# A change to a kernel

A Trainium2 kernel in Tile. Each change is traced through the code before it is run; then its result is given, and at the end why.

## The inputs

From the reference program:

~~~python
D_MODEL = 1024
BATCH = 1
SEQ = 2048
DEPTH = 2
N_EVEN = (DEPTH + 1) // 2
N_ODD = DEPTH // 2
NSA_HEADS = 8
NSA_KV_HEADS = 2
NSA_GROUP = NSA_HEADS // NSA_KV_HEADS
NSA_HEAD_DIM = 64
NSA_WIDTH = NSA_HEADS * NSA_HEAD_DIM
NSA_KV_WIDTH = NSA_KV_HEADS * NSA_HEAD_DIM
CMP_BLOCK = 32
CMP_STRIDE = 16
SLC_BLOCK = 64
SLC_TOPK = 8
WINDOW = 512
Q_BLOCK = 128
FORCE_BONUS = 1e4
NEG_INF = -1e30
SGU_GROUPS = 8
SGU_GROUP_DIM = 64
SGU_WIDTH = SGU_GROUPS * SGU_GROUP_DIM
SGU_CHUNK = 128
CONV_WIDTH = D_MODEL
CONV_KERNEL = 31
RMS_EPS = 1e-6
LN_EPS = 1e-5
EVEN_SPLIT_SIZES = (NSA_WIDTH, NSA_KV_WIDTH, NSA_KV_WIDTH, NSA_KV_WIDTH, NSA_KV_WIDTH,
                    NSA_KV_WIDTH, NSA_KV_WIDTH, 3 * NSA_HEADS, NSA_WIDTH,
                    SGU_WIDTH, SGU_WIDTH, SGU_WIDTH)
EVEN_IN_WIDTH = sum(EVEN_SPLIT_SIZES)
EVEN_MIX_WIDTH = NSA_WIDTH + SGU_WIDTH
kernel_name = "nsa_sgu_conformer_hybrid"
_first_inputs = setup_inputs
_narrow_inputs = setup_inputs
~~~

The reference program's inputs, by name, type and shape:

~~~text
x: float32 [1, 2048, 1024]
norm_pre: float32 [2, 1024]
norm_post: float32 [2, 1024]
even_w_in: float32 [1, 1024, 3352]
even_cmp_k_pe: float32 [1, 32, 64]
even_cmp_k_w1: float32 [1, 2048, 64]
even_cmp_k_w2: float32 [1, 64, 64]
even_cmp_v_pe: float32 [1, 32, 64]
even_cmp_v_w1: float32 [1, 2048, 64]
even_cmp_v_w2: float32 [1, 64, 64]
even_sgu_ln_g: float32 [1, 512]
even_sgu_ln_b: float32 [1, 512]
even_sgu_w: float32 [1, 8, 128, 128]
even_sgu_b: float32 [1, 8, 128]
even_w_out: float32 [1, 1024, 1024]
odd_w_in: float32 [1, 1024, 3072]
odd_dw_w: float32 [1, 31, 1024]
odd_dw_b: float32 [1, 1024]
odd_ln_g: float32 [1, 1024]
odd_ln_b: float32 [1, 1024]
odd_w_out: float32 [1, 1024, 1024]
~~~

## The kernel

This version passes the check below. Parts that the changes do not touch are left out, as marked.

~~~python
from contextlib import ExitStack
import concourse.bass as bass
import concourse.tile as tile
from concourse import mybir
from concourse.masks import make_identity
from concourse._compat import with_exitstack
F32 = mybir.dt.float32
F32R = mybir.dt.float32r
I32 = mybir.dt.int32
BF16 = mybir.dt.bfloat16
AF = mybir.ActivationFunctionType
ALU = mybir.AluOpType
AX = mybir.AxisListType
PSUM = bass.MemoryType.PSUM
DRAM = bass.MemoryType.DRAM
P = 128
S = 2048
D = 1024
KT = D // P
NT = S // P
HALF = 1024
NEG = -1e30
LOWEST = -3e38
PICKED = 1e30
TAPS = 31
RMS_EPS = 1e-6
LN_EPS = 1e-5
C_Q, C_KC, C_VC, C_KS, C_VS, C_KW, C_VW, C_G, C_ZA, C_U, C_V, C_ZB = (
    0, 512, 640, 768, 896, 1024, 1152, 1280, 1304, 1816, 2328, 2840)
def merge(a, na, b, nb):
    ia = ib = 0
    while a is not None or b is not None:
        if b is None or (a is not None and ia * nb <= ib * na):
            if next(a, merge) is merge:
                a = None
            ia += 1
        else:
            if next(b, merge) is merge:
                b = None
            ib += 1
class Trunk:
    def __init__(self, ctx, tc, args):
        self.tc, self.nc, self.a, self.ctx = tc, tc.nc, args, ctx
        self.n = 0
        self.turns = 0
    def name(self, s):
        self.n += 1
        return f"{s}_{self.n}"
    def pool(self, ctx, name, bufs=1, space=None):
        kw = {} if space is None else {"space": space}
        return ctx.enter_context(self.tc.tile_pool(name=name, bufs=bufs, **kw))
    def tile(self, pool, shape, dt, tag, bufs=None):
        kw = {} if bufs is None else {"bufs": bufs}
        return pool.tile(shape, dt, name=self.name(tag), tag=tag, **kw)
    def split(self, hi, lo, src, hi_eng, lo_eng):
        if hi_eng is self.nc.scalar:
            self.nc.scalar.copy(hi, src)
        else:
            hi_eng.tensor_copy(hi, src)
        lo_eng.tensor_tensor(lo, src, hi.bitcast(F32), ALU.subtract)
    def rstd(self, pool, out, mean_sq, eps):
        v = self.nc.vector
        shape = list(out.shape)
        x = self.tile(pool, shape, F32, "rs_x", 2)
        i = self.tile(pool, shape, I32, "rs_i", 2)
        t = self.tile(pool, shape, F32, "rs_t", 2)
        v.tensor_scalar(x, mean_sq, eps, None, ALU.add)
        v.tensor_scalar(i, x.bitcast(I32), 1, None, ALU.logical_shift_right)
        v.tensor_scalar(out.bitcast(I32), i, -1, 0x5F3759DF, ALU.mult, ALU.add)
        v.tensor_scalar(x, x, -0.5, None, ALU.mult)
        for _ in range(3):
            v.tensor_tensor(t, out, out, ALU.mult)
            v.tensor_tensor(t, t, x, ALU.mult)
            v.scalar_tensor_tensor(out, t, 1.5, out, ALU.add, ALU.mult)
    def load_w(self, pool, pieces):
        nc = self.nc
        n = sum(p.shape[1] for p in pieces)
        raw = self.tile(pool, [P, KT, n], F32, "wraw", 1)
# ... lines 79 to 83 left out
        hi = self.tile(pool, [P, KT, n], F32R, "whi")
        lo = self.tile(pool, [P, KT, n], F32R, "wlo")
        self.split(hi, lo, raw, nc.scalar, nc.gpsimd)
        return hi, lo
    def dense_T(self, w, c0, hs):
# ... lines 89 to 91 left out
        for hhi, hlo in hs:
            o = self.tile(self.ps, [P, 512], F32, "A")
            for k in range(KT):
                wk = slice(c0, c0 + P)
                nc.tensor.matmul(o, whi[:, k, wk], hhi[:, k], start=(k == 0), stop=False)
                nc.tensor.matmul(o, whi[:, k, wk], hlo[:, k], start=False, stop=False)
                nc.tensor.matmul(o, wlo[:, k, wk], hhi[:, k], start=False, stop=(k == KT - 1))
            outs.append(o)
        return outs
    def dense_N(self, out, h, t0, w, c0, n):
        nc = self.nc
        whi, wlo = w
        hhi, hlo = h
        for k in range(KT):
            nc.tensor.matmul(out, hhi[:, k, t0:t0 + P], whi[:, k, c0:c0 + n],
                             start=(k == 0), stop=False)
            nc.tensor.matmul(out, hhi[:, k, t0:t0 + P], wlo[:, k, c0:c0 + n],
                             start=False, stop=False)
            nc.tensor.matmul(out, hlo[:, k, t0:t0 + P], whi[:, k, c0:c0 + n],
                             start=False, stop=(k == KT - 1))
    def load_rows(self, pool, rows, tags=None, tag="xin", bufs=4):
        xs = []
        for j, r in enumerate(rows):
            if tags is None:
                x = self.tile(pool, [P, D], F32, tag, bufs)
            else:
                if j % 2 == 0:
                    pair = self.tile(pool, [P, 2, D], F32, tags[j // 2])
                x = pair[:, j % 2]
            self.nc.sync.dma_start(x, r)
            xs.append(x)
        return xs
    def normed_T(self, pool, xs, g, bufs, tags=("hhi", "hlo")):
        nc = self.nc
        hhi = self.tile(pool, [P, KT, 512], F32R, tags[0], bufs)
        hlo = self.tile(pool, [P, KT, 512], F32R, tags[1], bufs)
        ss = self.tile(pool, [P, 4], F32, "nss", 2)
        rs = self.tile(pool, [P, 4], F32, "nrs", 2)
        for j, x in enumerate(xs):
            junk = self.tile(pool, [P, D], BF16, "junk")
            nc.scalar.activation(junk, x, AF.Square, scale=1.0 / 32, accum_out=ss[:, j:j + 1])
        self.rstd(pool, rs, ss, RMS_EPS)
        for j, x in enumerate(xs):
            nc.vector.tensor_scalar(x, x, rs[:, j:j + 1], None, ALU.mult)
        for k in range(KT):
            pt = self.tile(self.ps, [P, 512], F32, "T", 2)
            for j in range(4):
                nc.tensor.transpose(pt[:, P * j:P * j + P], xs[j][:, P * k:P * k + P], self.ident)
            nc.scalar.activation(hhi[:, k], pt, AF.Copy, scale=g[:, k:k + 1])
            nc.vector.scalar_tensor_tensor(hlo[:, k], pt, g[:, k:k + 1], hhi[:, k].bitcast(F32),
                                           ALU.mult, ALU.subtract)
        return hhi, hlo
    def setup(self):
        nc, a = self.nc, self.a
        c = self.c = self.pool(self.ctx, "const")
        dr = self.dr = self.pool(self.ctx, "spill", 1, DRAM)
        self.q_d = dr.tile([2, 512, S], F32, name="q_d", tag="q_d")
        self.ksw_d = dr.tile([2, 256, S], F32, name="ksw_d", tag="ksw_d")
        self.vsw_d = dr.tile([S, 4, P], F32, name="vsw_d", tag="vsw_d")
        self.kvc_d = dr.tile([256, S], F32, name="kvc_d", tag="kvc_d")
        self.za_d = dr.tile([512, S], F32, name="za_d", tag="za_d")
        self.ab_d = dr.tile([D, S], F32, name="ab_d", tag="ab_d")
        self.x1_d = dr.tile([S, D], F32, name="x1_d", tag="x1_d")
        self.y_d = dr.tile([D, 8, 256], F32, name="y_d", tag="y_d")
        self.yc_d = dr.tile([D, 8, 256], F32, name="yc_d", tag="yc_d")
        self.z_d = dr.tile([D, 8, 256], F32, name="z_d", tag="z_d")
        self.dwr_d = dr.tile([D, 47], F32, name="dwr_d", tag="dwr_d")
        self.same = c.tile([P, 16], F32, name="same", tag="same")
        self.ident = c.tile([P, P], F32, name="ident", tag="ident")
        make_identity(nc, self.ident)
        nc.vector.tensor_reduce(self.same, self.ident.rearrange("q (j c) -> q c j", c=16), AX.X, ALU.add)
        self.gpre = c.tile([P, 2, KT], F32, name="gpre", tag="gpre")
    def load_gpre(self):
        for l in range(2):
            self.nc.sync.dma_start(self.gpre[:, l], self.a["norm_pre"][l].rearrange("(k p) -> p k", p=P))
    def setup_sgu(self, pool):
        nc, a = self.nc, self.a
        wn = self.tile(pool, [P, D], F32, "xin", 4).rearrange("p (g j) -> p g j", g=8)
# ... lines 170 to 172 left out
        self.sw_hi = pool.tile([P, 8, P], F32R, name="sw_hi", tag="sw_hi")
        self.sw_lo = pool.tile([P, 8, P], F32R, name="sw_lo", tag="sw_lo")
        for q in range(2):
            pt = self.tile(self.ps, [P, 512], F32, "T", 2)
# ... lines 177 to 180 left out
        self.sb = pool.tile([P, 8], F32, name="sb", tag="sb")
        nc.sync.dma_start(self.sb, a["even_sgu_b"][0].rearrange("g i -> i g"))
        self.sg = pool.tile([P, 2, 512], F32, name="sg", tag="sg")
# ... lines 184 to 186 left out
    def project(self, half):
        nc, a = self.nc, self.a
        W = a["even_w_in"][0]
# ... lines 190 to 192 left out
        rows = lambda s: [a["x"][0, r:r + P, :] for r in range(s, s + 512, P)]
# ... lines 194 to 201 left out
        def plain_T(w, c0, dst):
            for c, o in enumerate(self.dense_T(w, c0, hs)):
                st = self.tile(hp, [P, 512], F32, "stage", 4)
                nc.scalar.copy(st, o)
                nc.sync.dma_start(dst[:, t0 + 512 * c:t0 + 512 * c + 512], st)
        def split_T(w, c0, dst, f, scale):
            for c, o in enumerate(self.dense_T(w, c0, hs)):
                hi = self.tile(hp, [P, 512], F32R, "sthi", 2)
                lo = self.tile(hp, [P, 512], F32R, "stlo", 2)
                s = slice(t0 + 512 * c, t0 + 512 * c + 512)
                nc.scalar.mul(hi, o, scale)
                nc.vector.scalar_tensor_tensor(lo, o, scale, hi.bitcast(F32), ALU.mult, ALU.subtract)
                nc.sync.dma_start(dst[0, f:f + P, s], hi.bitcast(F32))
                nc.sync.dma_start(dst[1, f:f + P, s], lo.bitcast(F32))
        gvs = [self.tile(hp, [P, 4, 512], F32, "gv", 2) for _ in range(2)]
        wv.append(self.load_w(self.wp, [col(C_V + 256, 256)]))
        for i, w in enumerate(wv):
            for t in range(8):
                o = self.tile(self.ps, [P, 512], F32, "A")
# ... lines 221 to 227 left out
        for c in range(2):
            vhi = self.tile(hp, [P, 4, 512], F32R, "vhi")
            vlo = self.tile(hp, [P, 4, 512], F32R, "vlo")
            mv = self.tile(hp, [P, 4, 2], F32, "bmv", 2)
            rs = self.tile(hp, [P, 4], F32, "brs", 2)
            for t in range(4):
                st = self.tile(hp, [P, 6], F32, "bst", 2)
# ... lines 235 to 248 left out
            for g in range(8):
                o = self.tile(self.ps, [P, 512], F32, "A")
# ... lines 251 to 257 left out
        for t in range(8):
            o = self.tile(self.ps, [P, 512], F32, "A")
            self.dense_N(o[:, :280], hs[t // 4], P * (t % 4), w, 0, 280)
            kt = half * 8 + t
            st = self.tile(hp, [P, 4, P], F32R, "vstage", 2)
# ... lines 263 to 274 left out
        for i in range(4):
# ... lines 276 to 279 left out
            for c, o in enumerate(self.dense_T(wu, P * (i % 2), hs)):
                st = self.tile(hp, [P, 512], F32, "stage", 4)
                nc.scalar.activation(st, o, AF.Gelu_apprx_tanh)
                gu.append(st)
            for c, o in enumerate(self.dense_T(wz, P * (i % 2), hs)):
                st = gu[c]
                th = self.tile(hp, [P, 512], F32, "th", 2)
# ... lines 287 to 289 left out
                pt = self.tile(self.ps, [P, 512], F32, "T", 2)
# ... lines 291 to 296 left out
        for i in range(2):
            w = self.load_w(self.wp, [col(C_ZA + 256 * i, 256)])
            for j in range(2):
                f = 256 * i + P * j
                for c, o in enumerate(self.dense_T(w, P * j, hs)):
                    st = self.tile(hp, [P, 512], F32, "stage", 4)
                    th = self.tile(hp, [P, 512], F32, "th", 2)
# ... lines 304 to 307 left out
    def compress(self, pool):
# ... lines 309 to 312 left out
        w1s = self.tile(pool, [P, 2, 8, P], F32, "vlo")
        nc.gpsimd.memset(w1s, 0.0)
        for ty, nm in enumerate(("k", "v")):
            w2 = self.tile(pool, [P, P], F32, "w2")
            nc.gpsimd.memset(w2, 0.0)
            pe = self.tile(pool, [P, 32], F32, "pe")
# ... lines 319 to 322 left out
            o = self.tile(self.ps, [P, 512], F32, "A")
            src = self.tile(pool, [P, S], F32, "vhi")
            nc.sync.dma_start(src, self.kvc_d[P * ty:P * ty + P, :])
            w1d = a[f"even_cmp_{nm}_w1"][0].rearrange("(l d) e -> d l e", d=64)
            for l in range(32):
# ... lines 328 to 332 left out
                blk = self.tile(pool, [P, P], F32, "blk", 3)
                nc.vector.tensor_scalar(blk[:, :nb], src[:, l:l + 16 * nb - 15:16], pe[:, l:l + 1], None, ALU.add)
                nc.tensor.matmul(o[:, :nb], w1[:, l % 8], blk[:, :nb], start=(l == 0), stop=(l == 31))
            hs = self.tile(pool, [P, P], F32, "hs")
            th = self.tile(pool, [P, P], F32, "cth")
# ... lines 338 to 340 left out
            o2 = self.tile(self.ps, [P, 512], F32, "A")
# ... lines 342 to 354 left out
    def attention_consts(self, c):
        nc = self.nc
        self.winm = c.tile([P, 640], F32, name="winm", tag="winm")
# ... lines 358 to 362 left out
        self.cmpm = c.tile([P, 248], F32, name="cmpm", tag="cmpm")
# ... lines 364 to 367 left out
        self.rowok = c.tile([P, 1], F32, name="rowok", tag="rowok")
# ... lines 369 to 371 left out
        self.bonus = c.tile([P, NT, 32], F32, name="bonus", tag="bonus")
# ... lines 373 to 381 left out
    def load_q(self, qt):
        nc, ap = self.nc, self.ap_
        hi = self.tile(ap, [P, 8, P], F32R, "qhi", 3)
        lo = self.tile(ap, [P, 4, P], F32R, "qlo", 3)
        src = self.q_d[:, :, P * qt:P * qt + P].rearrange("y (h d) t -> y d h t", d=64)
        for g in range(2):
            r = slice(64 * g, 64 * g + 64)
            nc.sync.dma_start(hi[r].bitcast(F32), src[0])
            nc.sync.dma_start(lo[r].bitcast(F32), src[1, :, 4 * g:4 * g + 4])
        return hi, lo
    def load_kv(self, c):
        nc = self.nc
        s = slice(512 * c, 512 * c + 512)
        src = self.ksw_d[:, :, s].rearrange("x (y g d) t -> x g d y t", g=2, d=64)
        for g in range(2):
            r, q = slice(64 * g, 64 * g + 64), slice(64 - 64 * g, 128 - 64 * g)
            nc.sync.dma_start(self.K[r, :, g, s].bitcast(F32), src[0, g])
            nc.sync.dma_start(self.K[q, :, g, s].bitcast(F32), src[1, g])
        nc.sync.dma_start(self.V[:, 4 * c:4 * c + 4].bitcast(F32),
                          self.vsw_d[s].rearrange("(k p) y d -> p k y d", p=P))
    def scores(self, out, q, g, r, K, ks):
        nc = self.nc
        hi, lo = q
        rows = slice(64 * g, 64 * g + 64)
        nc.tensor.matmul(out, hi[:, 4 * g + r, :], K[:, g, ks], start=True, stop=False)
        nc.tensor.matmul(out, lo[rows, r, :], K[rows, g, ks], start=False, stop=True)
    def ttr(self, out, in0, mask, acc):
        self.nc.vector.tensor_tensor_reduce(out=out, in0=in0, in1=mask, scale=1.0, scalar=LOWEST,
                                            op0=ALU.add, op1=ALU.max, accum_out=acc)
    def stage_c(self, qt, g, q):
        nc, ap = self.nc, self.ap_
        Pc = self.tile(ap, [P, 4, P], F32, "Pc", 4)
        mx = self.tile(ap, [P, 4], F32, "cmx", 2)
        sm = self.tile(ap, [P, 4], F32, "csm", 2)
        o = self.tile(self.ps, [P, 4, P], F32, "A", 3)
# ... lines 417 to 429 left out
        if qt >= 4:
            pad = self.tile(ap, [P, 132], F32, "pad", 2)
            tmp = self.tile(ap, [P, P], F32, "ctmp", 2)
            imp = self.tile(ap, [P, 32], F32, "imp", 2)
            half = self.tile(ap, [P, 33], F32, "half", 2)
            top = self.tile(ap, [P, 8], F32, "top", 2)
            bm = self.tile(ap, [P, 32], F32, "bm", 4)
# ... lines 437 to 456 left out
    def stage_s(self, qt, g, pair, q, bm, out):
        nc, ap = self.nc, self.ap_
        mx = self.tile(ap, [P, 2, 2, 5], F32, "smx", 3)
        sm = self.tile(ap, [P, 2, 2], F32, "ssm", 3)
        nm = self.tile(ap, [P, 2, 2], F32, "nm", 3)
# ... lines 462 to 465 left out
        Ps = [self.tile(ap, [P, S], F32, "Ps", 4) for _ in range(2)]
        Pw = [self.tile(ap, [P, 640], F32, "Pw", 4) for _ in range(2)]
        out.append((Ps, Pw))
        for r in range(2):
# ... lines 470 to 472 left out
            for i, s in enumerate(range(w0, end, step)):
                o = self.tile(self.ps, [P, 512], F32, "A", 3)
# ... lines 475 to 480 left out
            for s in range(0, end, 512):
                e = min(s + 512, end)
                o = self.tile(self.ps, [P, 512], F32, "A", 3)
# ... lines 484 to 510 left out
    def stage_v(self, qt, g, pair, Pc, Ps, Pw):
        nc, ap = self.nc, self.ap_
        w0 = max(0, qt - 4)
        items = [([Pc[:, 2 * pair + r] for r in range(2)], self.Vc[:, g])]
        for k in range(w0, qt + 1):
            items.append(([Pw[r][:, P * (k - w0):P * (k - w0) + P] for r in range(2)], self.V[:, k, 2 + g]))
        for k in range(qt + 1):
            items.append(([Ps[r][:, P * k:P * k + P] for r in range(2)], self.V[:, k, g]))
        O = self.tile(self.ps, [P, 256], F32, "O", 1)
        def turn(i):
            two = items[i:i + 2]
            n = 256 * len(two)
            pt = self.tile(self.ps, [P, 512], F32, "T", 4)
            for j, (ps, _) in enumerate(two):
                for r in range(2):
                    c = 256 * j + P * r
                    nc.tensor.transpose(pt[:, c:c + P], ps[r], self.ident)
            hi = self.tile(ap, [P, 512], F32R, "pth", 5)
            lo = self.tile(ap, [P, 512], F32R, "ptl", 5)
            self.turns += 1
            if self.turns % 5:
                self.split(hi[:, :n], lo[:, :n], pt[:, :n], nc.scalar, nc.vector)
            else:
                raw = self.tile(ap, [P, 512], F32, "ptr", 2)
                nc.scalar.copy(raw[:, :n], pt[:, :n])
                nc.scalar.copy(hi[:, :n], pt[:, :n])
                nc.gpsimd.tensor_tensor(lo[:, :n], raw[:, :n], hi[:, :n].bitcast(F32), ALU.subtract)
            return hi, lo
        LAG = 6
        ready = {}
        for i in range(0, len(items) + LAG, 2):
            if i < len(items):
                ready[i] = turn(i)
            i -= LAG
            if i >= 0:
                hi, lo = ready.pop(i)
                for j, (_, v) in enumerate(items[i:i + 2]):
                    c = slice(256 * j, 256 * j + 256)
                    nc.tensor.matmul(O, v, hi[:, c], start=(i + j == 0), stop=False)
                    nc.tensor.matmul(O, v, lo[:, c], start=False, stop=(i + j == len(items) - 1))
            yield
        f = 256 * g + P * pair
        hd = lambda t: t.rearrange("(h d) t -> d h t", d=64)
        t = self.tile(ap, [64, 256], F32, "osum", 2)
        nc.scalar.copy(t, O[64:128, :])
        nc.vector.tensor_tensor(t, O[0:64, :], t, ALU.add)
        nc.sync.dma_start(hd(self.ab_d[f:f + P, P * qt:P * qt + P]), t.rearrange("d (h t) -> d h t", t=P))
        yield
    def attention(self):
        order = [*range(NT)]
        units = [(qt, g, p) for qt in order for g in range(2) for p in range(2)]
        q, c, loaded = {}, {}, [0]
        def front(i):
            if i >= len(units):
                return
            qt, g, p = units[i]
            if p == 0:
                if g == 0:
                    while loaded[0] <= qt // 4:
                        self.load_kv(loaded[0])
                        loaded[0] += 1
                    q[qt] = self.load_q(qt)
                c[qt, g] = self.stage_c(qt, g, q[qt])
        front(0)
        front(2)
        prev = None
        for i, (qt, g, p) in enumerate(units):
            if p == 0:
                front(i + 4)
            out = []
            n_s = 2 * (1 + (2 if qt >= 4 else 1) + (qt + 4) // 4)
            s = self.stage_s(qt, g, p, q[qt], c[qt, g][1], out)
            if prev is None:
                for _ in s:
                    pass
            else:
                pq = prev[0]
                n_v = (1 + pq + 1 + min(pq, 4) + 1 + 1) // 2 + 3
                merge(s, n_s, self.stage_v(*prev), n_v)
            prev = (qt, g, p, c[qt, g][0], *out[0])
        for _ in self.stage_v(*prev):
            pass
    def wout_pieces(self, W, raws, places):
        nc = self.nc
        w = {}
        for i in range(4):
            n, h = divmod(i, 2)
            raw = self.tile(*raws[i][:1], [P, 4, 512], F32, raws[i][1])
            nc.sync.dma_start(raw, W[512 * h:512 * h + 512, 512 * n:512 * n + 512]
                              .rearrange("(k p) n -> p k n", p=P))
            w[n, h] = [self.tile(pool, [P, 4, 512], F32R, tag) for pool, tag in places[i]]
            self.split(*w[n, h], raw, nc.scalar, nc.gpsimd)
        return w
    def out_project(self, lhs, w, gpost, scale, resid, write):
        nc, pool = self.nc, self.lp
        x = self.tile(pool, [P, D], F32, "x", 5)
        nc.sync.dma_start(x, resid)
        ss = self.tile(pool, [P, 2], F32, "oss", 2)
        rs = self.tile(pool, [P, 1], F32, "ors", 2)
        junk = self.tile(pool, [P, D], BF16, "junk")
        t = self.tile(pool, [P, D], F32, "yn")
        hhi, hlo = lhs
        ys = []
        for n in range(2):
            y = self.tile(self.ps, [P, 512], F32, "A")
            for k in range(KT):
                wh, wl = (part[:, k % 4] for part in w[n, k // 4])
                nc.tensor.matmul(y, hhi[:, k], wh, start=(k == 0), stop=False)
                nc.tensor.matmul(y, hhi[:, k], wl, start=False, stop=False)
                nc.tensor.matmul(y, hlo[:, k], wh, start=False, stop=(k == KT - 1))
            nc.scalar.activation(junk[:, 512 * n:512 * n + 512], y, AF.Square, scale=scale / 32,
                                 accum_out=ss[:, n:n + 1])
            ys.append(y)
        nc.vector.tensor_tensor(ss[:, 0:1], ss[:, 0:1], ss[:, 1:2], ALU.add)
        self.rstd(pool, rs, ss[:, 0:1], RMS_EPS)
        for n, y in enumerate(ys):
            c = slice(512 * n, 512 * n + 512)
            nc.vector.scalar_tensor_tensor(t[:, c], y, rs, gpost[:, c], ALU.mult, ALU.mult)
        nc.gpsimd.tensor_tensor(x, x, t, ALU.add)
        nc.sync.dma_start(write, x)
        return x
    def load_gpost(self, l, scale):
        g = self.tile(self.lp, [P, D], F32, "gpost")
        self.nc.sync.dma_start(g, self.a["norm_post"][l:l + 1, :].to_broadcast([P, D]))
        if scale != 1.0:
            self.nc.vector.tensor_scalar(g, g, scale, None, ALU.mult)
        return g
    def chunk_tags(self, c):
        return f"h{2 * c}", f"h{2 * c + 1}"
    def out1(self, inner):
        nc, a, lp = self.nc, self.a, self.lp
        w = self.wout_pieces(a["even_w_out"][0], [(lp, f"h{i}") for i in range(4)],
                             [[(inner, f"w{i}h"), (inner, f"w{i}l")] for i in range(4)])
        gpost = self.load_gpost(0, 1.0)
        hs, xs = [], []
        for i in range(NT):
            s = P * i
            raw = self.tile(lp, [P, 12, P], F32, ("wraw", "whiA", "wloA")[(i + 2) % 3])
            nc.sync.dma_start(raw[:, 0:8], self.ab_d[:, s:s + P].rearrange("(k p) t -> p k t", p=P))
            nc.sync.dma_start(raw[:, 8:12], self.za_d[:, s:s + P].rearrange("(k p) t -> p k t", p=P))
            nc.vector.tensor_tensor(raw[:, 0:4], raw[:, 0:4], raw[:, 8:12], ALU.mult)
            lhs = [self.tile(lp, [P, KT, P], F32R, "b4", 5) for _ in range(2)]
            self.split(*lhs, raw[:, 0:8], nc.scalar, nc.vector)
            if i in (4, 8):
                tags = self.chunk_tags(len(hs))
                norm = xs
                xs = []
            else:
                norm = None
            xs.append(self.out_project(lhs, w, gpost, 1.0, a["x"][0, s:s + P, :], self.x1_d[s:s + P, :]))
            if norm:
                hs.append(self.normed_T(lp, norm, self.gpre[:, 1], 1, tags))
        return hs
    def layer1_in(self, inner, half, hs, conv=None):
        nc, a, pool = self.nc, self.a, self.lp
        W = a["odd_w_in"][0]
        m0 = half * P
        by_phase = lambda t, c: t[:, :, 64 * c:64 * c + 64].rearrange("q p m -> q m p")
        flat = lambda t: t.rearrange("q (m p) -> q m p", p=8)
        self.piece = getattr(self, "piece", 0)
        def load(pieces):
            i, self.piece = self.piece, self.piece + 1
            raw = self.tile(pool, [P, KT, 256], F32, "wraw")
            o = 0
            for p in pieces:
                w = p.shape[1]
                nc.sync.dma_start(raw[:, :, o:o + w], p.rearrange("(k p) n -> p k n", p=P))
                o += w
            where, tag = ((pool, "A"), (inner, "B"))[i % 2]
            hi = self.tile(where, [P, KT, 256], F32R, "whi" + tag)
            lo = self.tile(where, [P, KT, 256], F32R, "wlo" + tag)
            self.split(hi, lo, raw, nc.scalar, nc.gpsimd)
            return hi, lo
        def gated(k):
            w = load([W[:, i * D + P * k:i * D + P * k + P] for i in range(2)])
            yt = self.tile(pool, [P, 8, P], F32, "b4", 5)
            th = self.tile(pool, [P, 2, 512], F32, "b4", 5)
            for c, o in enumerate(self.dense_T(w, P, hs)):
                nc.scalar.activation(th[:, c], o, AF.Tanh, scale=0.5)
            for c, o in enumerate(self.dense_T(w, 0, hs)):
                nc.vector.scalar_tensor_tensor(by_phase(yt, c), flat(th[:, c]), 1.0, flat(o),
                                               ALU.add, ALU.mult)
            nc.sync.dma_start(self.y_d[P * k:P * k + P, :, m0:m0 + P], yt)
        def zgate(k):
            w = load([W[:, 2 * D + P * k:2 * D + P * k + 256]])
            st = [self.tile(pool, [P, 8, P], F32, "b4", 5) for _ in range(2)]
            for c in range(2):
                th = self.tile(pool, [P, 2, 512], F32, "b4", 5)
                for j in range(2):
                    o, = self.dense_T(w, P * j, hs[c:c + 1])
                    nc.scalar.activation(th[:, j], o, AF.Tanh, scale=0.5)
                    nc.vector.scalar_tensor_tensor(by_phase(st[j], c), flat(th[:, j]), 1.0, flat(o),
                                                   ALU.add, ALU.mult)
            for j in range(2):
                nc.sync.dma_start(self.z_d[P * (k + j):P * (k + j) + P, :, m0:m0 + P], st[j])
        for k in range(KT):
            gated(k)
            if conv and k:
                conv(k - 1)
        zgate(0)
        if conv:
            conv(KT - 1)
        yield
        for k in range(2, KT, 2):
            zgate(k)
            yield
    def load_hs(self):
        return [self.normed_T(self.lp, self.load_rows(self.lp, [self.x1_d[r:r + P, :] for r in range(s, s + 512, P)],
                                                      tag="x", bufs=5),
                              self.gpre[:, 1], 1, self.chunk_tags(c))
                for c, s in enumerate((HALF, HALF + 512))]
    def conv_setup(self, c):
        nc, a = self.nc, self.a
        nq = 47
        dwn = self.tile(c, [P, D], F32, "xin", 4)[:TAPS]
        nc.sync.dma_start(dwn, a["odd_dw_w"][0])
        rev = self.tile(c, [TAPS, nq], F32, "rev")
# ... lines 728 to 730 left out
        dwr = self.tile(c, [P, KT, nq], F32, "dwr")
        for k in range(KT):
            o = self.tile(self.ps, [P, 512], F32, "A")
# ... lines 734 to 736 left out
    def conv_bias(self, pool, tmp):
        nc = self.nc
        b = self.tile(tmp, [P, KT], F32, "cb_in")
        nc.sync.dma_start(b, self.a["odd_dw_b"][0].rearrange("(k p) -> p k", p=P))
        out = self.tile(pool, [P, 8, KT], F32, "cb")
        o = self.tile(self.ps, [P, 512], F32, "A")
        for g in range(8):
            sel = self.tile(tmp, [P, 8, 16], F32, "cb_sel", 2)
            nc.vector.tensor_copy(sel, self.ident[:, None, 16 * g:16 * g + 16].to_broadcast([P, 8, 16]))
            nc.tensor.matmul(o[:, 8 * g:8 * g + 8], sel.rearrange("q p c -> q (p c)"), b, start=True, stop=True)
        nc.scalar.copy(out.rearrange("q g k -> q (g k)"), o[:, :64])
        self.cb = out
    def conv(self, pool, k):
        nc = self.nc
        nq = 47
        wt = self.tile(pool, [P, 8, 40], F32, "wt")
        for p in range(8):
            nc.sync.dma_start(wt[16 * p:16 * p + 16], self.dwr_d[P * k:P * k + P, 7 - p:nq - p]
                              .rearrange("(g c) q -> c g q", c=16))
        wh = self.tile(pool, [P, 8, 40], F32R, "wh", 2)
        wl = self.tile(pool, [P, 8, 40], F32R, "wl", 2)
        self.split(wh, wl, wt, nc.vector, nc.vector)
        cols = lambda t, g: t[:, g].bitcast(F32)[:, :, None].to_broadcast([P, 40, 16])
        chan = self.same[:, None, :].to_broadcast([P, 40, 16])
        shape = lambda t: t.rearrange("q j (x c) -> q (j x) c", c=16)
        by_row = lambda d, p: d[P * k:P * k + P, p, :].rearrange("(g c) m -> c g m", c=16)
        raw = self.tile(pool, [P, 8, 260], F32, "yraw")
        nc.gpsimd.memset(raw[:, :, 0:4], 0.0)
        for p in range(8):
            nc.sync.dma_start(raw[16 * p:16 * p + 16, :, 4:], by_row(self.y_d, p))
        hi = self.tile(pool, [P, 8, 260], F32R, "yhi")
        lo = self.tile(pool, [P, 8, 260], F32R, "ylo")
        for g2 in range(0, 8, 2):
            s2 = slice(g2, g2 + 2)
            self.split(hi[:, s2], lo[:, s2], raw[:, s2], nc.scalar, nc.vector)
            o = self.tile(self.ps, [P, 2, 256], F32, "A")
            for i in range(2):
                g = g2 + i
                ch = self.tile(pool, [P, 5, P], F32R, "ch", 2)
                cl = self.tile(pool, [P, 5, P], F32R, "cl", 2)
                nc.vector.tensor_tensor(shape(ch), cols(wh, g), chan, ALU.mult)
                nc.vector.tensor_tensor(shape(cl), cols(wl, g), chan, ALU.mult)
                n = 0
                for j in range(5):
                    s = slice(4 - j, 260 - j)
                    for w, y in ((ch, hi), (ch, lo), (cl, hi)):
                        nc.tensor.matmul(o[:, i], w[:, j], y[:, g, s], start=(n == 0), stop=(n == 14))
                        n += 1
                nc.scalar.activation(raw[:, g, 4:], o[:, i], AF.Identity, bias=self.cb[:, g, k:k + 1])
        for p in range(8):
            nc.sync.dma_start(by_row(self.yc_d, p), raw[16 * p:16 * p + 16, :, 4:])
    def layer1_consts(self):
        nc, a, pool = self.nc, self.a, self.lp
        cv = self.tile(pool, [P, 2, KT], F32, "cv")
        for i, nm in enumerate(("odd_ln_g", "odd_ln_b")):
            nc.sync.dma_start(cv[:, i], a[nm][0].rearrange("(k p) -> p k", p=P))
        self.hcv = self.tile(pool, [P, 2, KT], F32, "hcv")
        nc.vector.tensor_scalar(self.hcv, cv, 0.5, None, ALU.mult)
        self.mean1 = self.tile(pool, [P, P], F32, "mean1")
        nc.gpsimd.memset(self.mean1, 1.0 / D)
    def chunk2(self, d, c, q):
        h, p = c // 4, 2 * (c % 4)
        return d[512 * q:512 * q + 512, p:p + 2, P * h:P * h + P].rearrange("(k c) p m -> c k p m", c=P)
    def gated_norm(self, c):
        nc, pool = self.nc, self.lp
        v = nc.vector
        b4 = lambda: self.tile(pool, [P, 4, 256], F32, "b4", 5)
        wide = lambda t: t[:, None, :].to_broadcast([P, 4, 256])
        Y = [self.tile(pool, [P, 4, 256], F32, "x", 5) for _ in range(2)]
        for q in range(2):
            for i in range(4):
                h, p = c // 4, 2 * (c % 4)
                r = P * (4 * q + i)
                nc.sync.dma_start(Y[q][:, i].rearrange("c (p m) -> c p m", p=2),
                                  self.yc_d[r:r + P, p:p + 2, P * h:P * h + P])
        def mean(s):
            v.tensor_tensor(s[:, 0:2], s[:, 0:2], s[:, 2:4], ALU.add)
            v.tensor_tensor(s[:, 0], s[:, 0], s[:, 1], ALU.add)
            o = self.tile(self.ps, [P, 512], F32, "T", 2)
            nc.tensor.matmul(o[:, :256], self.mean1, s[:, 0], start=True, stop=True)
            return o[:, :256]
        s = b4()
        v.tensor_tensor(s, Y[0], Y[1], ALU.add)
        m = mean(s)
        sq = []
        for y in Y:
            v.tensor_tensor(y, y, wide(m), ALU.subtract)
            sq.append(b4())
            nc.scalar.activation(sq[-1], y, AF.Square)
        nc.gpsimd.tensor_tensor(sq[0], sq[0], sq[1], ALU.add)
        var = mean(sq[0])
        rs = self.tile(self.w2, [P, 256], F32, "lrs", 2)
        v.tensor_scalar(rs, var, LN_EPS, None, ALU.add)
        v.reciprocal(rs, rs)
        nc.scalar.sqrt(rs, rs)
        for q, y in enumerate(Y):
            z = b4()
            for i in range(4):
                h, p = c // 4, 2 * (c % 4)
                r = P * (4 * q + i)
                nc.sync.dma_start(z[:, i].rearrange("c (p m) -> c p m", p=2),
                                  self.z_d[r:r + P, p:p + 2, P * h:P * h + P])
            v.tensor_tensor(y, y, wide(rs), ALU.mult)
            for i in range(4):
                k = 4 * q + i
                nc.gpsimd.tensor_scalar(y[:, i], y[:, i], self.hcv[:, 0, k:k + 1], self.hcv[:, 1, k:k + 1],
                                        ALU.mult, ALU.add)
            t = b4()
            nc.scalar.activation(t, y, AF.Tanh)
            v.scalar_tensor_tensor(y, t, 1.0, y, ALU.add, ALU.mult)
            v.tensor_tensor(y, y, z, ALU.mult)
        return Y
    def gated_split(self, c, Y):
        nc = self.nc
        hi, lo = (self.tile(self.lp, [P, KT, 256], F32R, t) for t in self.chunk_tags(c % 2))
        for q, y in enumerate(Y):
            s = slice(4 * q, 4 * q + 4)
            self.split(hi[:, s], lo[:, s], y, nc.scalar, nc.vector)
        return hi, lo
    def out2(self, c, lhs, w, gpost):
        rows = lambda d: d.rearrange("(m p) d -> p m d", p=8)
        for i in range(2):
            h, p = c // 4, 2 * (c % 4) + i
            tok = lambda d: rows(d)[p, P * h:P * h + P, :]
            ts = slice(P * i, P * i + P)
            self.out_project([t[:, :, ts] for t in lhs], w, gpost, 0.5, tok(self.x1_d), tok(self.a["out"][0]))
    def tail(self):
        with ExitStack() as ctx:
            self.ps = self.pool(ctx, "ps2", 6, PSUM)
            lp = self.lp = self.pool(ctx, "late")
            with ExitStack() as c1:
                hs = self.out1(self.pool(c1, "o1"))
            inner = self.pool(ctx, "l1")
            self.layer1_consts()
            with ExitStack() as c2:
                self.conv_bias(lp, self.pool(c2, "cbs"))
            for _ in self.layer1_in(inner, 0, hs):
                pass
            c2 = ctx.enter_context(ExitStack())
            cp = self.pool(c2, "conv")
            z = self.layer1_in(inner, 1, self.load_hs(), lambda k: self.conv(cp, k))
            next(z)
            c2.close()
            wp = self.w2 = self.pool(ctx, "w2")
            next(z)
            Y = [self.gated_norm(0)]
            next(z)
            places = [[(wp, f"w{i}h"), (wp, f"w{i}l")] for i in range(3)] + [[(lp, "whiA"), (lp, "wloA")]]
            w = self.wout_pieces(self.a["odd_w_out"][0], [(lp, "wraw")] * 4, places)
            gpost = self.load_gpost(1, 0.5)
            Y.append(self.gated_norm(1))
            next(z)
            n = 8
            lhs = self.gated_split(0, Y[0])
            for c in range(n):
                if c + 1 < n:
                    nxt = self.gated_split(c + 1, Y[c + 1])
                if c + 2 < n:
                    Y.append(self.gated_norm(c + 2))
                self.out2(c, lhs, w, gpost)
                lhs = nxt
    def run(self):
        self.setup()
        mid = self.ctx.enter_context(ExitStack())
        c = self.pool(mid, "mid")
        self.Kc = c.tile([P, 2, P], F32R, name="Kc", tag="Kc")
        self.Vc = c.tile([P, 2, P], F32R, name="Vc", tag="Vc")
        self.gates = c.tile([P, NT, 24], F32, name="gates", tag="gates")
        with ExitStack() as ctx:
            self.ps = self.pool(ctx, "ps1", 4, PSUM)
            self.hp = self.pool(ctx, "hp")
            self.wp = self.pool(ctx, "wp", 2)
            for half in range(2):
                self.project(half)
            self.conv_setup(self.hp)
        with ExitStack() as ctx:
            kv = self.pool(ctx, "kv")
            self.K = kv.tile([P, 2, 2, S], F32R, name="K", tag="K")
            self.V = kv.tile([P, NT, 4, P], F32R, name="V", tag="V")
            with ExitStack() as c1:
                self.ps = self.pool(c1, "psa", 4, PSUM)
                self.ap_ = self.pool(c1, "attn")
                self.attention_consts(self.ap_)
                self.attention()
        mid.close()
        self.tail()
_INS = ["x", "norm_pre", "norm_post", "even_w_in", "even_cmp_k_pe", "even_cmp_k_w1", "even_cmp_k_w2",
        "even_cmp_v_pe", "even_cmp_v_w1", "even_cmp_v_w2", "even_sgu_ln_g", "even_sgu_ln_b",
        "even_sgu_w", "even_sgu_b", "even_w_out", "odd_w_in", "odd_dw_w", "odd_dw_b", "odd_ln_g",
        "odd_ln_b", "odd_w_out"]
@with_exitstack
def trunk_kernel(ctx: ExitStack, tc: tile.TileContext, args):
    Trunk(ctx, tc, args).run()
def kernel(**inputs):
# ... lines 931 to 935 left out
    for name in _INS:
        v = np.ascontiguousarray(inputs[name])
        arrays[f"in_{name}_dram"] = v
        args[name] = nc.dram_tensor(f"in_{name}_dram", v.shape, mybir.dt.from_np(v.dtype),
                                    kind="ExternalInput").ap()
    args["out"] = nc.dram_tensor("out_0_dram", (1, S, D), F32, kind="ExternalOutput").ap()
# ... lines 942 to 946 left out
~~~

## The check

Each version is built for the chip and then run in the instruction-level simulator with its race detector on. The run must end, and the outputs must be finite and agree with the reference within bounds. A version can fail by a data race, a semaphore race, a deadlock, NaN or inf, wrong values, a read of memory that it has not written, or a refusal by the build. The simulator fills memory that was never written with NaN and refuses most reads of bytes that still belong to an earlier tile. Tile gives a tile its slot at its first write; tiles of one tag take their slots in the order in which the code first writes them, while other ready work may be reordered; a deadlock over slots is found when the kernel is built. The race detector takes semaphore waits and drains, with what follows from them, as order. Queue order serves between TensorE's matmuls and transposes, except in the row-tile case below; on another engine it does not order a compute instruction's write after an earlier compute instruction's read, whatever the distance. It also counts as data races, when nothing orders them, two engines on one PSUM bank and 32-partition quadrant, reads included; two matmuls from different row tiles of one tiling mode into one bank and quadrant; and two Pool instructions in which different Q7 cores both read or both write the same 16 partitions, the cores being counted from each operand's start partition. A wait on an engine's compute instruction covers its earlier compute instructions. Most reads of SBUF or PSUM bytes last written under another tensor's name are refused, padding included.

## Change 1, to the kernel above

~~~diff
--- before.py
+++ after.py
@@ -27,6 +27,12 @@
 LN_EPS = 1e-5
 C_Q, C_KC, C_VC, C_KS, C_VS, C_KW, C_VW, C_G, C_ZA, C_U, C_V, C_ZB = (
     0, 512, 640, 768, 896, 1024, 1152, 1280, 1304, 1816, 2328, 2840)
+class Halves:
+    def __init__(self, parts):
+        self.parts = parts
+    def __getitem__(self, i):
+        p, k, *rest = i
+        return self.parts[k // 4][(p, k % 4, *rest)]
 def merge(a, na, b, nb):
     ia = ib = 0
     while a is not None or b is not None:
@@ -123,8 +129,9 @@
         return xs
     def normed_T(self, pool, xs, g, bufs, tags=("hhi", "hlo")):
         nc = self.nc
-        hhi = self.tile(pool, [P, KT, 512], F32R, tags[0], bufs)
-        hlo = self.tile(pool, [P, KT, 512], F32R, tags[1], bufs)
+        n = 2 * KT // len(tags)
+        parts = [self.tile(pool, [P, n, 512], F32R, t, bufs) for t in tags]
+        hhi, hlo = parts if len(tags) == 2 else (Halves(parts[0:2]), Halves(parts[2:4]))
         ss = self.tile(pool, [P, 4], F32, "nss", 2)
         rs = self.tile(pool, [P, 4], F32, "nrs", 2)
         for j, x in enumerate(xs):
@@ -590,10 +597,10 @@
             prev = (qt, g, p, c[qt, g][0], *out[0])
         for _ in self.stage_v(*prev):
             pass
-    def wout_pieces(self, W, raws, places):
+    def wout_pieces(self, W, raws, places, which=range(4), w=None):
         nc = self.nc
-        w = {}
-        for i in range(4):
+        w = w if w else {}
+        for i in which:
             n, h = divmod(i, 2)
             raw = self.tile(*raws[i][:1], [P, 4, 512], F32, raws[i][1])
             nc.sync.dma_start(raw, W[512 * h:512 * h + 512, 512 * n:512 * n + 512]
@@ -603,12 +610,6 @@
         return w
     def out_project(self, lhs, w, gpost, scale, resid, write):
         nc, pool = self.nc, self.lp
-        x = self.tile(pool, [P, D], F32, "x", 5)
-        nc.sync.dma_start(x, resid)
-        ss = self.tile(pool, [P, 2], F32, "oss", 2)
-        rs = self.tile(pool, [P, 1], F32, "ors", 2)
-        junk = self.tile(pool, [P, D], BF16, "junk")
-        t = self.tile(pool, [P, D], F32, "yn")
         hhi, hlo = lhs
         ys = []
         for n in range(2):
@@ -618,9 +619,17 @@
                 nc.tensor.matmul(y, hhi[:, k], wh, start=(k == 0), stop=False)
                 nc.tensor.matmul(y, hhi[:, k], wl, start=False, stop=False)
                 nc.tensor.matmul(y, hlo[:, k], wh, start=False, stop=(k == KT - 1))
+            ys.append(y)
+            yield
+        x = self.tile(pool, [P, D], F32, "x", 5)
+        nc.sync.dma_start(x, resid)
+        ss = self.tile(pool, [P, 2], F32, "oss", 2)
+        rs = self.tile(pool, [P, 1], F32, "ors", 2)
+        junk = self.tile(pool, [P, D], BF16, "junk")
+        t = self.tile(pool, [P, D], F32, "yn")
+        for n, y in enumerate(ys):
             nc.scalar.activation(junk[:, 512 * n:512 * n + 512], y, AF.Square, scale=scale / 32,
                                  accum_out=ss[:, n:n + 1])
-            ys.append(y)
         nc.vector.tensor_tensor(ss[:, 0:1], ss[:, 0:1], ss[:, 1:2], ALU.add)
         self.rstd(pool, rs, ss[:, 0:1], RMS_EPS)
         for n, y in enumerate(ys):
@@ -628,7 +637,7 @@
             nc.vector.scalar_tensor_tensor(t[:, c], y, rs, gpost[:, c], ALU.mult, ALU.mult)
         nc.gpsimd.tensor_tensor(x, x, t, ALU.add)
         nc.sync.dma_start(write, x)
-        return x
+        yield x
     def load_gpost(self, l, scale):
         g = self.tile(self.lp, [P, D], F32, "gpost")
         self.nc.sync.dma_start(g, self.a["norm_post"][l:l + 1, :].to_broadcast([P, D]))
@@ -636,10 +645,10 @@
             self.nc.vector.tensor_scalar(g, g, scale, None, ALU.mult)
         return g
     def chunk_tags(self, c):
-        return f"h{2 * c}", f"h{2 * c + 1}"
+        return [f"h{4 * c + i}" for i in range(4)]
     def out1(self, inner):
         nc, a, lp = self.nc, self.a, self.lp
-        w = self.wout_pieces(a["even_w_out"][0], [(lp, f"h{i}") for i in range(4)],
+        w = self.wout_pieces(a["even_w_out"][0], [(lp, f"h{i}") for i in range(4, 8)],
                              [[(inner, f"w{i}h"), (inner, f"w{i}l")] for i in range(4)])
         gpost = self.load_gpost(0, 1.0)
         hs, xs = [], []
@@ -657,7 +666,8 @@
                 xs = []
             else:
                 norm = None
-            xs.append(self.out_project(lhs, w, gpost, 1.0, a["x"][0, s:s + P, :], self.x1_d[s:s + P, :]))
+            *_, x = self.out_project(lhs, w, gpost, 1.0, a["x"][0, s:s + P, :], self.x1_d[s:s + P, :])
+            xs.append(x)
             if norm:
                 hs.append(self.normed_T(lp, norm, self.gpre[:, 1], 1, tags))
         return hs
@@ -701,19 +711,15 @@
                     nc.scalar.activation(th[:, j], o, AF.Tanh, scale=0.5)
                     nc.vector.scalar_tensor_tensor(by_phase(st[j], c), flat(th[:, j]), 1.0, flat(o),
                                                    ALU.add, ALU.mult)
+                    yield
             for j in range(2):
                 nc.sync.dma_start(self.z_d[P * (k + j):P * (k + j) + P, :, m0:m0 + P], st[j])
         for k in range(KT):
             gated(k)
             if conv and k:
                 conv(k - 1)
-        zgate(0)
-        if conv:
-            conv(KT - 1)
-        yield
-        for k in range(2, KT, 2):
-            zgate(k)
-            yield
+        for k in range(0, KT, 2):
+            yield from zgate(k)
     def load_hs(self):
         return [self.normed_T(self.lp, self.load_rows(self.lp, [self.x1_d[r:r + P, :] for r in range(s, s + 512, P)],
                                                       tag="x", bufs=5),
@@ -760,7 +766,7 @@
         chan = self.same[:, None, :].to_broadcast([P, 40, 16])
         shape = lambda t: t.rearrange("q j (x c) -> q (j x) c", c=16)
         by_row = lambda d, p: d[P * k:P * k + P, p, :].rearrange("(g c) m -> c g m", c=16)
-        raw = self.tile(pool, [P, 8, 260], F32, "yraw")
+        raw = self.tile(pool, [P, 8, 260], F32, "yraw", 2)
         nc.gpsimd.memset(raw[:, :, 0:4], 0.0)
         for p in range(8):
             nc.sync.dma_start(raw[16 * p:16 * p + 16, :, 4:], by_row(self.y_d, p))
@@ -797,69 +803,85 @@
     def chunk2(self, d, c, q):
         h, p = c // 4, 2 * (c % 4)
         return d[512 * q:512 * q + 512, p:p + 2, P * h:P * h + P].rearrange("(k c) p m -> c k p m", c=P)
-    def gated_norm(self, c):
+    def gated_norm(self, c, slots, hand):
         nc, pool = self.nc, self.lp
         v = nc.vector
         b4 = lambda: self.tile(pool, [P, 4, 256], F32, "b4", 5)
         wide = lambda t: t[:, None, :].to_broadcast([P, 4, 256])
-        Y = [self.tile(pool, [P, 4, 256], F32, "x", 5) for _ in range(2)]
-        for q in range(2):
+        if c < 2:
+            Y = [self.tile(pool, [P, 4, 256], F32, "x", 5) for _ in range(2)]
+        else:
+            y = self.tile(slots[0], [P, 8, 256], F32, slots[1])
+            Y = [y[:, 0:4], y[:, 4:8]]
+        h, p = c // 4, 2 * (c % 4)
+        def load(dst, src, q):
             for i in range(4):
-                h, p = c // 4, 2 * (c % 4)
                 r = P * (4 * q + i)
-                nc.sync.dma_start(Y[q][:, i].rearrange("c (p m) -> c p m", p=2),
-                                  self.yc_d[r:r + P, p:p + 2, P * h:P * h + P])
-        def mean(s):
+                nc.sync.dma_start(dst[:, i].rearrange("c (p m) -> c p m", p=2),
+                                  src[r:r + P, p:p + 2, P * h:P * h + P])
+        def fold(s):
             v.tensor_tensor(s[:, 0:2], s[:, 0:2], s[:, 2:4], ALU.add)
             v.tensor_tensor(s[:, 0], s[:, 0], s[:, 1], ALU.add)
+        def mean(s):
             o = self.tile(self.ps, [P, 512], F32, "T", 2)
             nc.tensor.matmul(o[:, :256], self.mean1, s[:, 0], start=True, stop=True)
             return o[:, :256]
+        for q in range(2):
+            load(Y[q], self.yc_d, q)
+        yield
         s = b4()
         v.tensor_tensor(s, Y[0], Y[1], ALU.add)
+        fold(s)
         m = mean(s)
+        yield
         sq = []
         for y in Y:
             v.tensor_tensor(y, y, wide(m), ALU.subtract)
             sq.append(b4())
             nc.scalar.activation(sq[-1], y, AF.Square)
         nc.gpsimd.tensor_tensor(sq[0], sq[0], sq[1], ALU.add)
+        yield
+        fold(sq[0])
         var = mean(sq[0])
+        yield
         rs = self.tile(self.w2, [P, 256], F32, "lrs", 2)
         v.tensor_scalar(rs, var, LN_EPS, None, ALU.add)
         v.reciprocal(rs, rs)
         nc.scalar.sqrt(rs, rs)
+        yield
+        if c < 2:
+            zs = [b4(), b4()]
+        else:
+            z = self.tile(pool, [P, 8, 256], F32, f"h{6 + c % 2}")
+            zs = [z[:, 0:4], z[:, 4:8]]
+        for q in range(2):
+            load(zs[q], self.z_d, q)
+        ts = []
         for q, y in enumerate(Y):
-            z = b4()
-            for i in range(4):
-                h, p = c // 4, 2 * (c % 4)
-                r = P * (4 * q + i)
-                nc.sync.dma_start(z[:, i].rearrange("c (p m) -> c p m", p=2),
-                                  self.z_d[r:r + P, p:p + 2, P * h:P * h + P])
             v.tensor_tensor(y, y, wide(rs), ALU.mult)
             for i in range(4):
                 k = 4 * q + i
-                nc.gpsimd.tensor_scalar(y[:, i], y[:, i], self.hcv[:, 0, k:k + 1], self.hcv[:, 1, k:k + 1],
-                                        ALU.mult, ALU.add)
-            t = b4()
-            nc.scalar.activation(t, y, AF.Tanh)
+                nc.scalar.activation(y[:, i], y[:, i], AF.Identity, scale=self.hcv[:, 0, k:k + 1],
+                                     bias=self.hcv[:, 1, k:k + 1])
+            ts.append(b4())
+            nc.scalar.activation(ts[q], y, AF.Tanh)
+        yield
+        for y, t, z in zip(Y, ts, zs):
             v.scalar_tensor_tensor(y, t, 1.0, y, ALU.add, ALU.mult)
-            v.tensor_tensor(y, y, z, ALU.mult)
-        return Y
-    def gated_split(self, c, Y):
-        nc = self.nc
-        hi, lo = (self.tile(self.lp, [P, KT, 256], F32R, t) for t in self.chunk_tags(c % 2))
+            nc.gpsimd.tensor_tensor(y, y, z, ALU.mult)
+        yield
+        hi, lo = (self.tile(pool, [P, KT, 256], F32R, f"h{2 * (c % 2) + i}") for i in range(2))
         for q, y in enumerate(Y):
             s = slice(4 * q, 4 * q + 4)
-            self.split(hi[:, s], lo[:, s], y, nc.scalar, nc.vector)
-        return hi, lo
-    def out2(self, c, lhs, w, gpost):
+            self.split(hi[:, s], lo[:, s], y, nc.scalar, nc.gpsimd)
+        hand[c] = hi, lo
+        yield
+    def out2(self, c, i, lhs, w, gpost):
         rows = lambda d: d.rearrange("(m p) d -> p m d", p=8)
-        for i in range(2):
-            h, p = c // 4, 2 * (c % 4) + i
-            tok = lambda d: rows(d)[p, P * h:P * h + P, :]
-            ts = slice(P * i, P * i + P)
-            self.out_project([t[:, :, ts] for t in lhs], w, gpost, 0.5, tok(self.x1_d), tok(self.a["out"][0]))
+        h, p = c // 4, 2 * (c % 4) + i
+        tok = lambda d: rows(d)[p, P * h:P * h + P, :]
+        ts = slice(P * i, P * i + P)
+        return self.out_project([t[:, :, ts] for t in lhs], w, gpost, 0.5, tok(self.x1_d), tok(self.a["out"][0]))
     def tail(self):
         with ExitStack() as ctx:
             self.ps = self.pool(ctx, "ps2", 6, PSUM)
@@ -875,26 +897,43 @@
             c2 = ctx.enter_context(ExitStack())
             cp = self.pool(c2, "conv")
             z = self.layer1_in(inner, 1, self.load_hs(), lambda k: self.conv(cp, k))
-            next(z)
+            step = lambda g, n=1: [next(g, None) for _ in range(n)]
+            step(z, 2)
+            self.conv(cp, KT - 1)
             c2.close()
             wp = self.w2 = self.pool(ctx, "w2")
-            next(z)
-            Y = [self.gated_norm(0)]
-            next(z)
+            n = 8
+            hand = {}
+            own = [None] * 2 + [(lp, "wraw"), (inner, "whiB"), (inner, "wloB"), (lp, "h4"), (lp, "h5"), (lp, "wraw")]
+            ln = [self.gated_norm(c, own[c], hand) for c in range(n)]
             places = [[(wp, f"w{i}h"), (wp, f"w{i}l")] for i in range(3)] + [[(lp, "whiA"), (lp, "wloA")]]
-            w = self.wout_pieces(self.a["odd_w_out"][0], [(lp, "wraw")] * 4, places)
+            zs = lambda: step(z)
+            l = lambda c: c < n and step(ln[c])
+            step(z, 4)
+            l(0), zs(), l(0), zs(), l(0), l(1), l(1), zs()
+            wout = lambda which, w=None: self.wout_pieces(self.a["odd_w_out"][0], [(lp, "wraw")] * 4, places, which, w)
+            w = wout(range(3))
+            l(0), l(1), zs(), l(0), l(1), zs(), l(0), l(1), zs(), l(0), l(1), zs()
+            wout([3], w)
             gpost = self.load_gpost(1, 0.5)
-            Y.append(self.gated_norm(1))
-            next(z)
-            n = 8
-            lhs = self.gated_split(0, Y[0])
+            l(2), zs(), l(1), zs(), l(2), zs(), zs()
+            l(0), l(2), l(2), l(3), l(3), l(4)
             for c in range(n):
-                if c + 1 < n:
-                    nxt = self.gated_split(c + 1, Y[c + 1])
-                if c + 2 < n:
-                    Y.append(self.gated_norm(c + 2))
-                self.out2(c, lhs, w, gpost)
-                lhs = nxt
+                t = [self.out2(c, i, hand[c], w, gpost) for i in range(2)]
+                step(t[0])
+                l(c + 2)
+                l(c + 1)
+                l(c + 3)
+                step(t[0])
+                l(c + 2)
+                step(t[0])
+                step(t[1])
+                l(c + 3)
+                l(c + 2)
+                step(t[1])
+                l(c + 4)
+                step(t[1])
+                l(c + 5)
     def run(self):
         self.setup()
         mid = self.ctx.enter_context(ExitStack())
~~~

### Trace

1. The diff, in order.
   - `Halves` is new. It indexes two parts by `k // 4`, `k % 4`.
   - `normed_T` allocates one tile per tag, `n = 2 * KT // len(tags)`.
   - `wout_pieces` gains `which` and `w`.
   - `out_project` becomes a generator with three yields. Its small tiles are allocated after the matmuls.
   - `chunk_tags` returns four tags. `out1` stages weights in `h4..h7`.
   - `zgate` yields per (c, j). `layer1_in` no longer runs the last conv.
   - conv's `yraw` gets 2 slots.
   - `gated_norm` becomes an 8-step generator using b4, x, wraw, whiB, wloB, h0..h7, PSUM "T" and `lrs`.
   - `out2` handles one half-chunk. `tail` has a hand-written interleave.

2. `Halves` and `normed_T`. With four tags n = 16 // 4 = 4, so each part is [P, 4, 512], 8 KiB. `hhi[:, 5]` gives p = slice, k = 5, hence `parts[1][(:, 1)]`; k = 0 gives part 0 row 0, k = 7 gives part 1 row 3. All rows are written for k = 0..7 before `dense_T` reads them. With the default two tags n = 8 and `hhi, hlo = parts` keeps plain tiles. `dense_T` is partly left out, but its printed reads `hhi[:, k]` fit `Halves`.

3. `out1`. Weight staging in h4..h7 ends at the splits. Chunk 0 (i = 4) takes h0..h3 and chunk 1 (i = 8) takes h4..h7. `*_, x` collects two Nones and then x. At i = 4 four old x tiles plus the new one fill the 5 slots, and `normed_T` frees four before i = 5.

4. Space, in bytes per partition.
   - late: h 65536, wraw 8192, whiA and wloA 16384, b4 20480, x 20480, gpost 4096, yn 4096, junk 2048, about 1344 of small tiles; 142656.
   - const 640; l1 16384.
   - conv: wt 1280, wh and wl 5120, yraw 16640, yhi and ylo 16640, ch and cl 10240; 49920.
   - w2: 6 × 8192 + 2048 = 51200, as before the change.
   The conv phase totals 209600 and the w2 phase 210880, against about 208 KiB, the usable size the Trainium skill's SBUF page gives. The enlarged conv pool stays below w2, so the peak does not rise.

5. `z` yields 4 × 4 = 16 times, and a 17th step issues the last z_d stores. `step(z, 2)` + `step(z, 4)` reach 6; the three `zs()` of the next line reach 9; four more reach 13; the last four reach 17. Every store is issued. conv(7) runs after all `gated` calls, so y_d is complete.

6. Does `gated_norm` read z_d too early? l(0) takes its step 6 around z step 11, when half 1 of z_d is incomplete. For c = 0, h = c // 4 = 0, so the columns are 0:128, written by the half-0 pass. Chunk 4 is the first to read h = 1, and its step 6 comes inside the loop, after z step 17.

7. Step counts per chunk. On entering the loop: l0 has 8, l1 7, l2 4, l3 2, l4 1. Trip c = 0 runs l2 step 5, l1 step 8, l3 step 3, l2 step 6, l3 step 4, l2 step 7, l4 step 2, l5 step 1. The state afterwards is l1 8, l2 7, l3 4, l4 2, l5 1: the same shape shifted by one. `hand[c + 1]` is thus set during trip c. On the last trip c = 7 all `l` calls exceed n and do nothing.

8. Weight slots. Half 1 uses pieces 12..23, so zgate(0, 2, 4, 6) are pieces 20..23 in A, B, A, B. zgate(4) last reads whiA at z step 12; `wout([3], w)` writes whiA after step 13. zgate(6) reads whiB until step 16; Y3 and Y4 claim whiB and wloB after step 17. wraw goes zgate(4), three wout pieces, zgate(6), wout piece 3, Y2, Y7. Y2 is last read at l2 step 8 (trip 1), and Y7 starts at the end of trip 2. `w` is non-empty at the second call, so the same dict gains (1, 1).

9. h slots. h0..h3 take the splits and h6, h7 take z, all after z step 17, when hs is finished. h0 is reused for c = 2 in trip 1, after trip 0's matmuls. Y5 in h4 and Y6 in h5 first write after trips 0 and 1. No old reader comes later in code.

10. Does b4 (5 slots) deadlock? At l0 step 6 the live tiles are st0, st1 and th of zgate(4), plus z0, z1: five. Then t0 is a sixth. Its slot can come from th, released by z step 12, whose matmul, tanh and combine touch existing b4 tiles only and need nothing from t0.

11. Next in b4 order: l1 step 6 claims four (z0', z1', t0', t1') after l0 step 7 frees its four and the st stores finish. z step 13 claims th as the fifth, and st0 must wait for l1 step 7, later in code. That step reads only t', z' and Y1; none depends on zgate(6). Blocked th and st work holds PSUM "A" tiles, six slots, none needed by l1 step 7. So the oversubscription delays work but makes no cycle. After that st0, st1, th and s make at most four; in the loop sq0 plus two ts make three.

12. Other tags. PSUM "T" has 2 slots: m1 with var0, var2 with m3, var3 with m4 and, shifted by one each trip, up to var6 with m7 are the peaks, each two. A 6 + T 2 = 8 banks. `lrs`: l0 step 6 precedes l1 step 5. x: Y0 and Y1 take four, the first `out_project` x the fifth, the next reuses Y0a, done at l0 step 8.

13. Operands and races. `activation(Identity, scale=[P,1], bias=[P,1])` in place computes func(scale·in + bias), matching the old multiply-add. The Pool multiply and Pool split read SBUF only, as the Trainium skill's PSUM page requires of GpSimd, and start at partition 0, so each core keeps its own partitions. In `out_project` ScalarE and VectorE reads of one y bank belong to one tensor, which Tile orders. DRAM tiles carry tracked dependencies. conv's second yraw slot is fully written (memset columns 0:4, loads 4:260) before the split.

14. Weighing. No read precedes its writer, and the space peak is unchanged. The riskiest point is b4 around l0 and l1 step 6, where first writes wait on later code; `v.scalar_tensor_tensor(y, t, 1.0, y, ALU.add, ALU.mult)` and z step 12 free slots without needing the waiting tiles. The left-out lines do not decide this. The forecast is a pass, with a slot deadlock as the residual risk.

Verdict before the run: it passes the check (chance of passing: 82 in 100).

### Result

The version passed the check.

## Why change 1 passed

A near version deadlocked:

~~~text
DeadlockException: Deadlock detected!
Tile h6_4350_23096 (needed by I-23097, InstDMACopy from kernel.py::820) is waiting for a slot of tag 'h6' of pool 'late' (bufs=1); all of that tag's slots are held by h6_3952_19733.
Tile h7_4382_23317 (needed by I-23318, InstDMACopy from kernel.py::820) is waiting for a slot of tag 'h7' of pool 'late' (bufs=1); all of that tag's slots are held by h7_3953_19734.
Tile h4_4374_23241 (needed by I-23242, InstDMACopy from kernel.py::820) is waiting for a slot of tag 'h4' of pool 'late' (bufs=1); all of that tag's slots are held by h4_3950_19731.
[cut]
~~~

From that version to this one:

~~~diff
--- before.py
+++ after.py
@@ -767,5 +767,5 @@
         shape = lambda t: t.rearrange("q j (x c) -> q (j x) c", c=16)
         by_row = lambda d, p: d[P * k:P * k + P, p, :].rearrange("(g c) m -> c g m", c=16)
-        raw = self.tile(pool, [P, 8, 260], F32, "yraw")
+        raw = self.tile(pool, [P, 8, 260], F32, "yraw", 2)
         nc.gpsimd.memset(raw[:, :, 0:4], 0.0)
         for p in range(8):
@@ -910,5 +910,5 @@
             zs = lambda: step(z)
             l = lambda c: c < n and step(ln[c])
-            step(z, 2)
+            step(z, 4)
             l(0), zs(), l(0), zs(), l(0), l(1), l(1), zs()
             wout = lambda which, w=None: self.wout_pieces(self.a["odd_w_out"][0], [(lp, "wraw")] * 4, places, which, w)
~~~

The tightest place is tag "wraw", one slot. `zgate(6)` needs it for its weight load, and so does `Y2`, which holds it from l(2) step 1 to step 8.

At step 6 `Y2` needs a z tile in `h6`. That tag is held by the layer-1 input until `zgate(6)` has done its matmuls. So `zgate(6)` must load before `Y2` claims "wraw".

The second `step` call, `step(z, 4)`, ensures it: 2 + 4 + 3 + 4 = 13 steps of `z` precede `wout([3], w)` and the first `l(2)`, and step 13 is the load.

With `step(z, 2)` only 11 steps precede `l(2)`. Step 13 then falls after it. The cycle is: the raw load waits for `Y2`, `Y2` waits for `h6`, `h6` waits for `zgate(6)`, which waits for its raw load.

The message fits. `h6`, `h7` and `h4` wait for slots held by the older `h6_3952_19733`, `h7_3953_19734`, `h4_3950_19731`. By their tags and the `load` line they name, the tiles that wait are the z tiles of chunks 2 and 3 and `Y5`. The holders, numbered 3950, 3952 and 3953, fit the `h4`..`h7` parts that one `normed_T` call names in a row: the second chunk of the layer-1 input. The "wraw" link is not in the visible lines; it follows from the code. The other line that differs, the slots of `yraw`, concerns the conv pool alone and has no part in this cycle; the kernel before the change passed with one slot. The rule, that tiles of one tag are first written in code order, comes from the check's statement. Not run: with 15 steps in all, the last `z_d` stores would also be missing.

On a chip. No chip run of this version is shown, and a pass in the simulator leaves that open.

The trace in hindsight. The forecast was right. Step 8 decided it by setting out the order "zgate(4), three wout pieces, zgate(6), wout piece 3, Y2, Y7", together with step 5's counts. Step 9 gave the other half, that `h6` and `h7` are taken after the last step of `z`. The two were never joined into the cycle that threatened, and step 14 put the residual risk on b4 instead.

Recounted: 17 steps of `z`, the eight steps per chunk, 209600 and 210880 bytes.

The pass settles the b4 doubt of steps 10 and 11 for the build. Step 2 touched `dense_T`, partly left out, through its printed reads only.

To carry over. When generators are interleaved by hand over one-slot tags, count the steps to each first write and check that no tile claims a slot ahead of work that still needs that slot and must finish before that tile's own later needs, across different tags, can be met.
